# Deeper buffering of the softmax-probability tiles in a two-layer FoX/MoBA/memory attention trunk

A Trainium2 kernel in Tile, reviewed for correctness before it was run.

## The reference

~~~python
import math
import jax, jax.numpy as jnp
from jax import lax
import numpy as np
D_MODEL = 1024
BATCH = 1
SEQ = 256
DEPTH = 2
N_MIXERS = 2
N_SELF_HEADS = 12
N_MEM_HEADS = 4
HEAD_DIM = 64
SELF_WIDTH = N_SELF_HEADS * HEAD_DIM
MEM_WIDTH = N_MEM_HEADS * HEAD_DIM
MIX_WIDTH = SELF_WIDTH + MEM_WIDTH
N_MEM = 256
D_FF = -(-8 * D_MODEL // (3 * 256)) * 256
FOX_Q_BLOCK = 128
MOBA_BLOCK = 256
MOBA_TOPK = 3
MOBA_Q_CHUNK = 32
N_FOX_LAYERS = (DEPTH + 1) // 2
N_MOBA_LAYERS = DEPTH // 2
FOX_PROJ = 3 * SELF_WIDTH + N_SELF_HEADS + MEM_WIDTH
MOBA_PROJ = 3 * SELF_WIDTH + MEM_WIDTH
NEG = -1e30
RMS_EPS = 1e-6
kernel_name = "hybrid_fox_moba_memory_trunk"
def rms_norm(x, g):
    xf = x.astype(jnp.float32)
    y = xf * lax.rsqrt(jnp.mean(xf * xf, axis=-1, keepdims=True) + RMS_EPS)
    return (y * g.astype(jnp.float32)).astype(x.dtype)
def split_heads(t, n_heads):
    b, s, _ = t.shape
    return t.reshape(b, s, n_heads, HEAD_DIM).transpose(0, 2, 1, 3)
def merge_heads(t):
    b, h, s, d = t.shape
    return t.transpose(0, 2, 1, 3).reshape(b, s, h * d)
def alibi_slopes(n_heads):
    return 2.0 ** (-8.0 * jnp.arange(1, n_heads + 1, dtype=jnp.float32) / n_heads)
def fox_attention(q, k, v, log_f):
    B, H, S, Dh = q.shape
    F = jnp.cumsum(log_f, axis=-1)
    scale = Dh ** -0.5
    kpos = jnp.arange(S)
    def one_block(i):
        start = i * FOX_Q_BLOCK
        qb = lax.dynamic_slice_in_dim(q, start, FOX_Q_BLOCK, axis=2)
        Fq = lax.dynamic_slice_in_dim(F, start, FOX_Q_BLOCK, axis=2)
        tq = start + jnp.arange(FOX_Q_BLOCK)
        s = (jnp.einsum('bhqd,bhkd->bhqk', qb, k).astype(jnp.float32) * scale
             + Fq[..., :, None] - F[..., None, :])
        s = jnp.where(tq[:, None] >= kpos[None, :], s, NEG)
        p = jax.nn.softmax(s, axis=-1)
        return jnp.einsum('bhqk,bhkd->bhqd', p.astype(v.dtype), v)
    out = lax.map(one_block, jnp.arange(S // FOX_Q_BLOCK))
    return out.transpose(1, 2, 0, 3, 4).reshape(B, H, S, Dh)
def moba_attention(q, k, v, slopes):
    B, H, S, Dh = q.shape
    L = MOBA_BLOCK
    nb = -(-S // L)
    S_pad = nb * L
    K = min(MOBA_TOPK, nb)
    pad = [(0, 0), (0, 0), (0, S_pad - S), (0, 0)]
    qp, kp, vp = jnp.pad(q, pad), jnp.pad(k, pad), jnp.pad(v, pad)
    kb = kp.reshape(B, H, nb, L, Dh)
    vb = vp.reshape(B, H, nb, L, Dh)
    kmean = jnp.mean(kb.astype(jnp.float32), axis=3)
    scale = Dh ** -0.5
    blk_ids = jnp.arange(nb)
    bi = jnp.arange(B)[:, None, None, None]
    hi = jnp.arange(H)[None, :, None, None]
    sl = slopes[None, :, None, None]
    def one_chunk(c):
        start = c * MOBA_Q_CHUNK
        qc = lax.dynamic_slice_in_dim(qp, start, MOBA_Q_CHUNK, axis=2)
        tq = start + jnp.arange(MOBA_Q_CHUNK)
        own = start // L
        gate = jnp.einsum('bhqd,bhnd->bhqn', qc.astype(jnp.float32), kmean)
        gate = jnp.where(blk_ids < own, gate, NEG)
        _, idx = lax.top_k(gate, K)
        valid = idx < own
        ksel = kb[bi, hi, idx]
        vsel = vb[bi, hi, idx]
        s_sel = jnp.einsum('bhqd,bhqkld->bhqkl', qc, ksel).astype(jnp.float32) * scale
        kpos_sel = idx[..., None] * L + jnp.arange(L)
        dist_sel = (tq[None, None, :, None, None] - kpos_sel).astype(jnp.float32)
        s_sel = jnp.where(valid[..., None], s_sel - sl[..., None] * dist_sel, NEG)
        s_sel = s_sel.reshape(B, H, MOBA_Q_CHUNK, K * L)
        kown = lax.dynamic_slice_in_dim(kp, own * L, L, axis=2)
        vown = lax.dynamic_slice_in_dim(vp, own * L, L, axis=2)
        opos = own * L + jnp.arange(L)
        dist_own = (tq[:, None] - opos[None, :]).astype(jnp.float32)
        s_own = (jnp.einsum('bhqd,bhld->bhql', qc, kown).astype(jnp.float32) * scale
                 - sl * dist_own)
        s_own = jnp.where(dist_own >= 0, s_own, NEG)
        p = jax.nn.softmax(jnp.concatenate([s_sel, s_own], axis=-1), axis=-1)
        p_sel = p[..., :K * L].astype(v.dtype)
        p_own = p[..., K * L:].astype(v.dtype)
        vsel = vsel.reshape(B, H, MOBA_Q_CHUNK, K * L, Dh)
        return (jnp.einsum('bhqm,bhqmd->bhqd', p_sel, vsel)
                + jnp.einsum('bhql,bhld->bhqd', p_own, vown))
    out = lax.map(one_chunk, jnp.arange(S_pad // MOBA_Q_CHUNK))
    out = out.transpose(1, 2, 0, 3, 4).reshape(B, H, S_pad, Dh)
    return out[:, :, :S]
def memory_attention(qm, mk, mv):
    s = jnp.einsum('bhsd,bhnd->bhsn', qm, mk).astype(jnp.float32) * (HEAD_DIM ** -0.5)
    p = jax.nn.softmax(s, axis=-1)
    return jnp.einsum('bhsn,bhnd->bhsd', p.astype(mv.dtype), mv)
def setup_inputs(seed: int = 0) -> dict:
    key = jax.random.key(seed)
    ks = jax.random.split(key, 14)
    f32 = jnp.float32
    x = jax.random.normal(ks[0], (BATCH, SEQ, D_MODEL), f32)
    mem = jax.random.normal(ks[1], (BATCH, N_MEM, D_MODEL), f32)
    norm_mix = 1.0 + 0.02 * jax.random.normal(ks[2], (DEPTH, D_MODEL), f32)
    norm_mem = 1.0 + 0.02 * jax.random.normal(ks[3], (DEPTH, D_MODEL), f32)
    norm_ffn = 1.0 + 0.02 * jax.random.normal(ks[4], (DEPTH, D_MODEL), f32)
    norm_final = 1.0 + 0.02 * jax.random.normal(ks[5], (D_MODEL,), f32)
    w_in_fox = jax.random.normal(ks[6], (N_FOX_LAYERS, D_MODEL, FOX_PROJ), f32) * D_MODEL ** -0.5
    b_fgate = jax.random.uniform(ks[7], (N_FOX_LAYERS, N_SELF_HEADS), f32, 1.0, 4.0)
    w_in_moba = jax.random.normal(ks[8], (N_MOBA_LAYERS, D_MODEL, MOBA_PROJ), f32) * D_MODEL ** -0.5
    w_mem_kv = jax.random.normal(ks[9], (DEPTH, D_MODEL, 2 * MEM_WIDTH), f32) * D_MODEL ** -0.5
    w_out = jax.random.normal(ks[10], (DEPTH, MIX_WIDTH, D_MODEL), f32) * MIX_WIDTH ** -0.5
    w_gate_up = jax.random.normal(ks[11], (DEPTH, D_MODEL, 2 * D_FF), f32) * D_MODEL ** -0.5
    w_down = jax.random.normal(ks[12], (DEPTH, D_FF, D_MODEL), f32) * D_FF ** -0.5
    return {"x": x, "mem": mem, "norm_mix": norm_mix, "norm_mem": norm_mem,
            "norm_ffn": norm_ffn, "norm_final": norm_final, "w_in_fox": w_in_fox,
            "b_fgate": b_fgate, "w_in_moba": w_in_moba, "w_mem_kv": w_mem_kv,
            "w_out": w_out, "w_gate_up": w_gate_up, "w_down": w_down}
def reference(x, mem, norm_mix, norm_mem, norm_ffn, norm_final, w_in_fox, b_fgate,
              w_in_moba, w_mem_kv, w_out, w_gate_up, w_down):
    slopes = alibi_slopes(N_SELF_HEADS)
    h = x
    for i in range(DEPTH):
        xn = rms_norm(h, norm_mix[i])
        mn = rms_norm(mem, norm_mem[i])
        mkv = mn @ w_mem_kv[i]
        mk = split_heads(mkv[..., :MEM_WIDTH], N_MEM_HEADS)
        mv = split_heads(mkv[..., MEM_WIDTH:], N_MEM_HEADS)
        j = i // N_MIXERS
        if i % N_MIXERS == 0:
            proj = xn @ w_in_fox[j]
            q = split_heads(proj[..., :SELF_WIDTH], N_SELF_HEADS)
            k = split_heads(proj[..., SELF_WIDTH:2 * SELF_WIDTH], N_SELF_HEADS)
            v = split_heads(proj[..., 2 * SELF_WIDTH:3 * SELF_WIDTH], N_SELF_HEADS)
            f_logit = proj[..., 3 * SELF_WIDTH:3 * SELF_WIDTH + N_SELF_HEADS]
            qm = split_heads(proj[..., 3 * SELF_WIDTH + N_SELF_HEADS:], N_MEM_HEADS)
            log_f = jax.nn.log_sigmoid(f_logit.astype(jnp.float32)
                                       + b_fgate[j].astype(jnp.float32))
            self_out = fox_attention(q, k, v, log_f.transpose(0, 2, 1))
        else:
            proj = xn @ w_in_moba[j]
            q = split_heads(proj[..., :SELF_WIDTH], N_SELF_HEADS)
            k = split_heads(proj[..., SELF_WIDTH:2 * SELF_WIDTH], N_SELF_HEADS)
            v = split_heads(proj[..., 2 * SELF_WIDTH:3 * SELF_WIDTH], N_SELF_HEADS)
            qm = split_heads(proj[..., 3 * SELF_WIDTH:], N_MEM_HEADS)
            self_out = moba_attention(q, k, v, slopes)
        mem_out = memory_attention(qm, mk, mv)
        heads = jnp.concatenate([merge_heads(self_out), merge_heads(mem_out)], axis=-1)
        h = h + heads @ w_out[i]
        hn = rms_norm(h, norm_ffn[i])
        gu = hn @ w_gate_up[i]
        h = h + (jax.nn.silu(gu[..., :D_FF]) * gu[..., D_FF:]) @ w_down[i]
    return rms_norm(h, norm_final)
_drawn_inputs = setup_inputs
def setup_inputs(seed=0):
    import zlib
    import numpy as np
    out = dict(_drawn_inputs(seed))
    spreads = {}
    factors = {'norm_mix': 3.76, 'norm_mem': 8.0, 'norm_ffn': 2.828, 'norm_final': 2.701}
    for name, (base, spread) in spreads.items():
        noise = np.random.default_rng([zlib.crc32(name.encode()), seed]).standard_normal(out[name].shape)
        drawn = base * np.exp(spread * noise) if base else spread * noise
        out[name] = __import__('jax').numpy.asarray(drawn.astype(out[name].dtype))
    for name, factor in factors.items():
        out[name] = (out[name] * factor).astype(out[name].dtype)
    return out
~~~

## The kernel before

This version deadlocked:

~~~text
DeadlockException: Deadlock detected!
Tile xk05_1301 (needed by I-1302, InstMemset from kernel.py::257) is waiting for a slot of tag 'pair' of pool 'acts' (bufs=3); all of that tag's slots are held by xk02_1010, xk03_1026, xk04_1285.
Tile pT_m00_998 (needed by I-1000, InstTensorCopy from kernel.py::354) is waiting for a slot of tag 'probs' of pool 'acts' (bufs=3); all of that tag's slots are held by p_m01_919, p_s00_886, p_s01_977.
Tile raw19_1217 (needed by I-1218, InstDMACopy from kernel.py::159) is waiting for a slot of tag 'raw' of pool 'weights' (bufs=4); all of that tag's slots are held by raw15_716, raw16_790, raw17_930, raw18_1091.
If the tiles on a line above must be live at the same time, raise bufs= for their tag or give some of them another tag.
  line 705, in kernel: with tile.TileContext(nc) as tc:
~~~

~~~python
from contextlib import ExitStack, nullcontext
import numpy as np
import concourse.bass as bass
import concourse.tile as tile
from concourse import mybir
from concourse._compat import with_exitstack
F32 = mybir.dt.float32
F32R = mybir.dt.float32r
BF16 = mybir.dt.bfloat16
AF = mybir.ActivationFunctionType
ALU = mybir.AluOpType
AX = mybir.AxisListType
PE, DVE, ACT, POOL, SP = (getattr(mybir.EngineType, e) for e in ("PE", "DVE", "Activation", "Pool", "SP"))
P = 128
D = 1024
S = 256
NT = S // P
KD = D // P
H = 12
HM = 4
DH = 64
SW = H * DH
MW = HM * DH
DFF = 2816
FC = 256
NFC = DFF // FC
NEG = -1e30
EPS = 1e-6
UNIT = 2048
HALF = UNIT // 2
HEAD = 384
RAW = 2 * (S + SW + H)
WORK_BUFS = 7
PAIR_BUFS = 3
WARM = 12
FACTORS_AT = 2
MEM_AHEAD = 3
MEM_AT = (1, 1)
GATE_PARTS = 3
IDLE = ((7, 2, 2), (3, 2, 2))
IDLE_MEM = (1, 1)
SOFTMAX_STEPS = (2, 3)
TURN_STEPS = 2
URGENT = 75
def _slopes():
    return (2.0 ** (-8.0 * np.arange(1, H + 1, dtype=np.float32) / np.float32(H))).astype(np.float32)
def _constants():
    i = np.arange(P)
    ident = np.eye(P, dtype=np.float32)
    prefix = np.concatenate(
        [np.where(i[:, None] <= i[None, :], -1.0, 0.0), np.full((P, P), -1.0)], axis=1
    ).astype(np.float32)
    dist = i[:, None] + P - np.arange(2 * P)[None, :]
    mask = np.where(dist < 0, NEG, 0.0).astype(np.float32)
    dist = np.where(dist < 0, 3e38, dist).astype(np.float32)
    return [ident, prefix, mask, dist]
class Plan:
    def __init__(self, a):
        self.shapes, self.blocks, self.U = [], [], {}
        U = self.U
        xT = np.ascontiguousarray(a["x"][0].T)
        memT = np.ascontiguousarray(a["mem"][0].T)
        for i in range(2):
            w = a["w_in_fox"][0] if i == 0 else a["w_in_moba"][0]
            nv = SW + (H if i == 0 else 0)
            U["vf", i] = []
            for u in range(4):
                cols = w[:, 2 * SW:2 * SW + nv]
                if i == 0:
                    cols = np.concatenate([xT, cols], axis=1)
                U["vf", i].append(self.unit([cols], 2 * u, 2, 0, cols.shape[1]))
            for g in range(3):
                if g == MEM_AT[i]:
                    if i == 0:
                        U["memT", 0] = self.unit([memT], 0, KD, 0, S)
                        self.mkv(a, 0)
                    U["qm", i] = self.unit([w], 0, KD, 2 * SW + nv, MW)
                U["qk", i, g] = [self.unit([w[:, :SW], w[:, SW:]], 4 * u, 4, g * 2 * P, 2 * P) for u in range(2)]
            U["out", i] = [self.unit([a["w_out"][i]], 2 * j, 2, 0, D) for j in (3, 0, 1, 2)]
            U["gu", i], U["dn", i] = {}, {}
            wgu = a["w_gate_up"][i]
            for c in range(NFC):
                U["gu", i][c, 0] = self.gate_up(wgu, 2 * c)
                if c == NFC - 1:
                    U["gu", i][c, 1] = self.gate_up(wgu, 2 * c + 1)
                if c > 0:
                    U["dn", i][c - 1] = self.unit([a["w_down"][i]], 2 * (c - 1), 2, 0, D)
                if c < NFC - 1:
                    U["gu", i][c, 1] = self.gate_up(wgu, 2 * c + 1)
            U["dn", i][NFC - 1] = self.unit([a["w_down"][i]], 2 * (NFC - 1), 2, 0, D)
            if i == 0:
                U["memT", 1] = self.unit([memT], 0, KD, 0, S)
                self.mkv(a, 1)
    def mkv(self, a, i):
        self.U["mkv", i] = [self.unit([a["w_mem_kv"][i]], 4 * u, 4, 0, 2 * MW) for u in range(2)]
    def gate_up(self, w, f):
        w = w.reshape(KD, P, 2, DFF // P, P)[:, :, :, f]
        self.blocks.append(w.transpose(1, 2, 0, 3).reshape(-1))
        self.shapes.append((2 * KD, 1, P))
        return len(self.shapes) - 1
    def unit(self, ws, k0, nk, c0, n):
        parts = [w[k0 * P:(k0 + nk) * P, c0:c0 + n].reshape(nk, P, n) for w in ws]
        self.blocks.append(np.stack(parts, axis=2).transpose(1, 0, 2, 3).reshape(-1))
        self.shapes.append((nk, len(ws), n))
        return len(self.shapes) - 1
@with_exitstack
def trunk(ctx: ExitStack, tc: tile.TileContext, plan, stream, x, gains, norm_final, square, mem, out):
    nc = tc.nc
    cp = ctx.enter_context(tc.tile_pool(name="const", bufs=1))
    wp = ctx.enter_context(tc.tile_pool(name="weights", bufs=4))
    ap = ctx.enter_context(tc.tile_pool(name="acts", bufs=2))
    sp = ctx.enter_context(tc.tile_pool(name="small", bufs=4))
    dp = ctx.enter_context(tc.tile_pool(name="dram", bufs=1, space=bass.MemoryType.DRAM))
    pp = ctx.enter_context(tc.tile_pool(name="psum", bufs=8, space=bass.MemoryType.PSUM))
    gT = cp.tile([P, KD, 6], F32, name="gT")
    nc.scalar.dma_start(gT.rearrange("p k j -> p (k j)"), gains)
    sq = cp.tile([P, square.shape[1]], F32, name="sq")
    h = [cp.tile([P, D], F32, name=f"h{t}") for t in range(NT)]
    ident = sq[:, 0:P]
    prefix = sq[:, P:3 * P]
    mask = sq[:, 3 * P:5 * P]
    dist = sq[:, 5 * P:7 * P]
    slopes = _slopes()
    bfg = sq[:, 7 * P:7 * P + H]
    minus_half = cp.tile([P, 1], F32, name="minus_half")
    nc.gpsimd.memset(minus_half, -0.5)
    mem_t = [ap.tile([P, 2, 512], F32, tag="probs", name=f"mem{t}", bufs=3).rearrange("p a s -> p (a s)") for t in range(NT)]
    def load_x():
        for t in range(NT):
            nc.sync.dma_start(h[t], x[0, t * P:(t + 1) * P, :])
        nc.sync.dma_start(sq, square)
    def bank(name):
        return Bank(pp.tile([P, 512], F32, tag="bank", name=name))
    class Bank:
        def __init__(self, t):
            self.t, self.fresh = t, True
        def mm(self, o, lhsT, rhs, stop=False):
            nc.tensor.matmul(o, lhsT, rhs, start=self.fresh, stop=stop, skip_group_check=True)
            self.fresh = False
    U = plan.U
    raw_only = {U["memT", 0], U["memT", 1]}
    halves = [(i, j * (sh[0] // 2), sh[0] // 2) for i, sh in enumerate(plan.shapes) if i not in raw_only for j in range(2)]
    starts = np.concatenate([[0], np.cumsum([P * int(np.prod(sh)) for sh in plan.shapes])])
    ready, raws, counts = {}, {}, [0, 0]
    AHEAD, FETCH = 5, 3
    ahead = [AHEAD]
    def fetch():
        i = counts[0]
        if i == U["mkv", 0][1]:
            for t in range(NT):
                nc.sync.dma_start(mem_t[t], mem[0, t * P:(t + 1) * P, :])
        sh = plan.shapes[i]
        n = int(np.prod(sh))
        raw = wp.tile([P, RAW], F32, tag="raw", name=f"raw{i}", bufs=4)
        raws[i] = raw[:, :n].rearrange("p (a b c) -> p a b c", a=sh[0], b=sh[1])
        src = stream[int(starts[i]):int(starts[i + 1])].rearrange("(p c) -> p c", p=P)
        cuts = [0, n // 2, n] if i == 0 else [0, n]
        for c0, c1 in zip(cuts, cuts[1:]):
            yield lambda c0=c0, c1=c1: nc.sync.dma_start(raw[:, c0:c1], src[:, c0:c1])
        counts[0] += 1
    def fetch_to(n):
        while counts[0] < min(len(plan.shapes), n):
            for f in fetch():
                f()
    def split():
        i, k0, nk = halves[counts[1]]
        fetch_to(i + 1 + FETCH)
        sh = plan.shapes[i][1:]
        with_x = i in U["vf", 0]
        if with_x:
            sh = (1, sh[1] - S)
        n = nk * sh[0] * sh[1]
        hi = wp.tile([P, HALF], F32R, tag="hi", name=f"hi{i}_{k0}", bufs=7)
        lo = wp.tile([P, HALF], F32R, tag="lo", name=f"lo{i}_{k0}", bufs=7)
        src = raws[i][:, k0, 0, S:] if with_x else raws[i][:, k0:k0 + nk].rearrange("p a b c -> p (a b c)")
        for c0, c1 in ((0, HEAD), (HEAD, n)) if counts[1] == 0 else ((0, n),):
            nc.scalar.activation(hi[:, c0:c1], src[:, c0:c1], AF.Copy)
            if with_x and c0 == 0:
                split_first(i, k0)
            nc.vector.tensor_sub(lo[:, c0:c1], src[:, c0:c1], hi[:, c0:c1].bitcast(F32))
        hv, lv = (v[:, :n].rearrange("p (a b c) -> p a b c", a=nk, b=sh[0]) for v in (hi, lo))
        for kk in range(nk):
            ready[i, k0 + kk] = (hv[:, kk], lv[:, kk], counts[1])
        counts[1] += 1
    def weights(i, kk):
        while (i, kk) not in ready:
            split()
        while counts[1] < min(len(halves), ready[i, kk][2] + 1 + ahead[0]):
            split()
        return ready[i, kk][:2]
    def split_ps(hi, lo, ps, scale=None):
        if scale is None:
            nc.scalar.activation(hi, ps, AF.Copy)
            nc.vector.tensor_sub(lo, ps, hi.bitcast(F32))
        else:
            nc.scalar.activation(hi, ps, AF.Identity, scale=scale)
            nc.vector.scalar_tensor_tensor(lo, ps, scale, hi.bitcast(F32), op0=ALU.mult, op1=ALU.subtract)
    def mean_square(src, name):
        junk = ap.tile([P, D], BF16, tag="work", name=f"junk_{name}", bufs=WORK_BUFS)
        ms = sp.tile([P, 1], F32, tag="ms", name=f"ms_{name}")
        nc.scalar.activation(junk[:, :src.shape[-1]], src, AF.Square, scale=D ** -0.5, accum_out=ms)
        return ms
    def factor(src, name):
        ms = mean_square(src, name)
        return inverse_root(ms, EPS, name)
    powers = []
    def inverse_root(ms, more, name):
        me = sp.tile([P, 1], F32, tag="me", name=f"me_{name}")
        nc.vector.tensor_scalar_add(me, ms, more)
        rs = sp.tile([P, 1], F32, tag="rs", name=f"rs_{name}", bufs=8)
        powers.append(nc.gpsimd.tensor_tensor(rs, me, minus_half, op=ALU.pow).ins)
        return rs
    def spread(rs, name, scales, tag):
        b = bank(f"rsb_ps_{name}")
        for t in range(NT):
            b.mm(b.t[:, t * P:(t + 1) * P], rs[t].to_broadcast([P, P]), ident, stop=True)
        n = len(scales)
        r = ap.tile([P, n, S], F32, tag=f"rsb_{tag}", name=f"rsb_{name}", bufs=1)
        for j, v in enumerate(scales):
            nc.scalar.activation(r[:, j, :], b.t[:, :S], AF.Copy, scale=v)
        return r
    def xposed(name):
        xs = ap.tile([P, KD, 2, S], F32R, tag="x", name=f"x_{name}", bufs=2)
        return xs[:, :, 0, :], xs[:, :, 1, :], xs
    def transpose_x(src, t, half, banks):
        for j in range(4):
            b = banks[2 * half + j // 2]
            k = half * 4 + j
            nc.tensor.transpose(b.t[:, (j % 2) * S + t * P:(j % 2) * S + (t + 1) * P], src[:, k * P:(k + 1) * P], ident)
    def split_t(half, gain, dst, banks):
        for j in range(4):
            b = banks[2 * half + j // 2]
            k = half * 4 + j
            split_ps(dst[0][:, k, :], dst[1][:, k, :], b.t[:, (j % 2) * S:(j % 2 + 1) * S], gT[:, k, gain:gain + 1])
    def split_x(i, gain, dst, ks=range(KD)):
        fetch_to(i + 1)
        for k in ks:
            split_ps(dst[0][:, k, :], dst[1][:, k, :], raws[i][:, k, 0, :], gT[:, k, gain:gain + 1])
    x0 = xposed("x0")
    def split_first(i, kk):
        k = 2 * U["vf", 0].index(i) + kk
        split_ps(x0[0][:, k, :], x0[1][:, k, :], raws[i][:, kk, 0, :S], gT[:, k, 0:1])
    def tok(xs, k, t):
        return xs[0][:, k, t * P:(t + 1) * P], xs[1][:, k, t * P:(t + 1) * P]
    def prod(b, o, st, mv, stop):
        b.mm(o, st[0], mv[0])
        b.mm(o, st[1], mv[0])
        b.mm(o, st[0], mv[1], stop=stop)
    vsb = [cp.tile([P, H, DH], F32, name=f"v{t}") for t in range(NT)]
    fd = dp.tile([H, S], F32, name="fd")
    fk = cp.tile([P, H, S], F32, name="fk")
    mks = [cp.tile([P, 2, 2 * S], F32R, name=f"mk{p}") for p in range(HM // 2)]
    mvs = [cp.tile([P, HM, DH], F32, name=f"mv{t}") for t in range(NT)]
    HOME = [slice(a * DH, (a + 1) * DH) for a in range(2)]
    def no_lo(dst):
        for a in range(2):
            nc.gpsimd.memset(dst[HOME[1 - a], a, S:].bitcast(F32), 0.0)
    rs_mem = []
    rsb_mem = []
    def mem_kv(i):
        xs = xposed(f"mem{i}")
        split_x(U["memT", i], 2 + i, xs, range(MEM_AHEAD))
        yield
        kb, vb = bank(f"mk_ps{i}"), bank(f"mv_ps{i}")
        for u in range(2):
            for kk in range(4):
                wh, wl = weights(U["mkv", i][u], kk)
                k = 4 * u + kk
                mv_ = (xs[0][:, k, :], xs[1][:, k, :])
                if k + MEM_AHEAD < KD:
                    split_x(U["memT", i], 2 + i, xs, (k + MEM_AHEAD,))
                for p in range(HM // 2):
                    c = slice(p * P, (p + 1) * P)
                    prod(kb, kb.t[:, p * S:(p + 1) * S], (wh[:, 0, c], wl[:, 0, c]), mv_, k == KD - 1)
                for t in range(NT):
                    c = slice(MW, 2 * MW)
                    prod(vb, vb.t[:, t * S:(t + 1) * S], tok(xs, k, t), (wh[:, 0, c], wl[:, 0, c]), k == KD - 1)
                if kk % 2 and k < KD - 1:
                    yield
        if i == 0:
            rsb_mem.append(spread(rs_mem, "mem", (1.0,), "mem")[:, 0, :])
        mk = ap.tile([P, HM // 2, S], F32, tag="work", name=f"mk{i}", bufs=WORK_BUFS)
        nc.vector.tensor_mul(mk, kb.t.rearrange("p (a s) -> p a s", a=2), rsb_mem[0].unsqueeze(1).to_broadcast([P, 2, S]))
        for p in range(HM // 2):
            split_keys(mks[p], mk[:, p])
        for t in range(NT):
            nc.scalar.activation(mvs[t][:, :, 0:DH], vb.t[:, t * S:(t + 1) * S].rearrange("p (a d) -> p a d", d=DH),
                                 AF.Copy, scale=rs_mem[t])
        yield
    ENG = (nc.gpsimd, nc.vector)
    def split_queries(dst, q):
        for a in range(2):
            nc.scalar.activation(dst[HOME[a], a], q[HOME[a]], AF.Copy)
        for a in range(2):
            r = ENG[a].tensor_sub(dst[HOME[1 - a], a], q[HOME[a]], dst[HOME[a], a].bitcast(F32))
        return r
    def split_keys(dst, k):
        for a in range(2):
            nc.scalar.activation(dst[HOME[a], a, :S], k[HOME[a]], AF.Copy)
            nc.scalar.activation(dst[HOME[1 - a], a, :S], k[HOME[a]], AF.Copy)
        for a in range(2):
            ENG[a].tensor_sub(dst[HOME[a], a, S:], k[HOME[a]], dst[HOME[a], a, :S].bitcast(F32))
    def attend(name, xq, xk, vt, h0, idle, bias, dst, kt):
        causal = bias is not None
        nk = (1, 2) if causal else (2, 2)
        blocks = [(kk, qt) for kk in range(2) for qt in range(NT) if kk < nk[qt]]
        for _ in range(idle - 1):
            yield
        if causal:
            more = bias(h0)
        yield
        sb = [bank(f"s_{name}_{a}") for a in range(2)]
        for a in range(2):
            for qt in range(NT):
                o, q = sb[a].t[:, qt * S:(qt + 1) * S], slice(qt * P, (qt + 1) * P)
                sb[a].mm(o, xq[:, a, q], xk[:, a, :S])
                sb[a].mm(o, xq[:, a, q], xk[:, a, S:], stop=True)
        nmax = sp.tile([P, 2, NT], F32, tag="nmax", name=f"nmax_{name}")
        pr = ap.tile([P, 2, 512], F32, tag="probs", name=f"p_{name}", bufs=3)
        with tc.high_priority(offset=URGENT):
            for a in range(2):
                for qt in range(NT):
                    c = slice(qt * S, qt * S + nk[qt] * P)
                    if causal:
                        nc.vector.tensor_tensor_reduce(pr[:, a, c], sb[a].t[:, c], more[qt][:, a], scale=-1.0, scalar=-NEG,
                                                       op0=ALU.add, op1=ALU.min, accum_out=nmax[:, a, qt:qt + 1])
                    else:
                        nc.vector.tensor_reduce(nmax[:, a, qt:qt + 1], sb[a].t[:, c], axis=AX.X, op=ALU.max, negate=True)
            total = sp.tile([P, 2, NT], F32, tag="total", name=f"total_{name}")
            rc = sp.tile([P, 2, NT], F32, tag="rc", name=f"rc_{name}")
            for a in range(2):
                for qt in range(NT):
                    c, j = slice(qt * S, qt * S + nk[qt] * P), slice(qt, qt + 1)
                    src, scale = (pr[:, a, c], -1.0) if causal else (sb[a].t[:, c], 1.0)
                    nc.scalar.activation(pr[:, a, c], src, AF.Exp, bias=nmax[:, a, j], scale=scale, accum_out=total[:, a, j])
        yield
        with tc.high_priority(offset=URGENT):
            for a in range(2):
                nc.vector.reciprocal(rc[:, a], total[:, a])
                for qt in range(NT):
                    c = slice(qt * S, qt * S + nk[qt] * P)
                    nc.vector.tensor_scalar_mul(pr[:, a, c], pr[:, a, c], rc[:, a, qt:qt + 1])
        for _ in range(SOFTMAX_STEPS[causal] - 1):
            yield
        tb = [bank(f"pT_{name}_{a}") for a in range(2)]
        for a in range(2):
            for n, (kk, qt) in enumerate(blocks):
                c = qt * S + kk * P
                nc.tensor.transpose(tb[a].t[:, n * P:(n + 1) * P], pr[:, a, c:c + P], ident)
        pT = ap.tile([P, 2, 512], F32, tag="probs", name=f"pT_{name}", bufs=3)
        width = len(blocks) * P
        with tc.high_priority(offset=URGENT):
            nc.scalar.activation(pT[:, 0, :width], tb[0].t[:, :width], AF.Copy)
            nc.vector.tensor_copy(pT[:, 1, :width], tb[1].t[:, :width])
        for _ in range(TURN_STEPS):
            yield
        ob = bank(f"o_{name}")
        for a in range(2):
            ob.fresh = True
            o = ob.t[a * DH:(a + 1) * DH, :]
            ob.mm(o[:, :S], vt[0][:, h0 + a, :], pT[:, a, :S])
            ob.mm(o[:, 2 * S - width:S], vt[1][:, h0 + a, :], pT[:, a, S:width], stop=True)
        with tc.high_priority(offset=URGENT):
            split_ps(dst[0][:, kt, :], dst[1][:, kt, :], ob.t[:, :S])
        yield
    def wake_exp(src):
        one = sp.tile([P, 1], F32, tag="one", name="one", bufs=1)
        nc.scalar.activation(one, src, AF.Exp, scale=0.0)
    active = []
    mem_done = {}
    def step():
        for g in list(active):
            if next(g, "end") == "end":
                active.remove(g)
    def mixer(i, xs, rs):
        w0 = SW // 2
        nv = SW + (H if i == 0 else 0)
        cols = [(0, w0), (w0, nv - w0)]
        vb = [[bank(f"v_ps{i}{t}{c}") for c in range(2)] for t in range(NT)]
        def v_tile(k, t):
            wh, wl = weights(U["vf", i][k // 2], k % 2)
            for c in range(2):
                cs = slice(cols[c][0], cols[c][0] + cols[c][1])
                prod(vb[t][c], vb[t][c].t[:, :cols[c][1]], tok(xs, k, t), (wh[:, 0, cs], wl[:, 0, cs]), k == KD - 1)
        with tc.manual_schedule(engines={ACT, DVE}) if i == 0 else nullcontext():
            order = [(k, t) for k in range(KD) for t in range(NT)]
            if i == 1:
                order.sort(key=lambda kt: (kt[0] // 4, kt[1], kt[0]))
            for k, t in order:
                if i == 0:
                    ahead[0] = min(AHEAD, KD + 1 - k)
                v_tile(k, t)
                if i == 0 and (k, t) == (FACTORS_AT, 1):
                    rs.extend(factor(h[t_], f"x0{t_}") for t_ in range(NT))
            if i == 0:
                z = sp.tile([P, NT, H], F32, tag="z", name="z", bufs=1)
                for t in range(NT):
                    nc.vector.scalar_tensor_tensor(z[:, t], vb[t][1].t[:, w0:w0 + H], rs[t], bfg, op0=ALU.mult, op1=ALU.add)
            for t in range(NT):
                for c in range(2):
                    dst = vsb[t][:, 6 * c:6 * c + 6, 0:DH]
                    src = vb[t][c].t[:, :w0].rearrange("p (a d) -> p a d", d=DH)
                    if c == 0:
                        nc.scalar.activation(dst, src, AF.Copy, scale=rs[t])
                    else:
                        nc.vector.tensor_scalar_mul(dst, src, rs[t])
            if i == 0:
                na = sp.tile([P, NT, H], F32, tag="na", name="na", bufs=1)
                nc.vector.scalar_tensor_tensor(na, z, -1.0, z, op0=ALU.mult, op1=ALU.min)
                e = sp.tile([P, NT, H], F32, tag="e", name="e", bufs=1)
                nc.scalar.activation(e, na, AF.Exp)
                l = sp.tile([P, NT, H], F32, tag="l", name="l", bufs=1)
                nc.scalar.activation(l, e, AF.Ln, bias=1.0)
                lf = cp.tile([P, NT, H], F32, name="lf")
                nc.vector.scalar_tensor_tensor(lf, z, 0.0, l, op0=ALU.min, op1=ALU.subtract)
        ahead[0] = AHEAD
        if i == 0:
            fq = cp.tile([P, NT, H], F32, name="fq")
        def gate_sums():
            yield
            fb = bank("F_ps")
            fb.mm(fb.t[:H, 0:S], lf[:, 0], prefix)
            fb.mm(fb.t[:H, P:S], lf[:, 1], prefix[:, 0:P], stop=True)
            fr = ap.tile([P, 2, S], F32, tag="work", name="fr", bufs=WORK_BUFS)[:H, 0]
            nc.vector.tensor_copy(fr, fb.t[:H, :S])
            nc.sync.dma_start(fd, fr)
            gb = bank("Fq_ps")
            for t in range(NT):
                for u in range(t + 1):
                    gb.mm(gb.t[:, t * H:(t + 1) * H], prefix[:, (t - u) * P:(t - u + 1) * P], lf[:, u], stop=u == t)
            nc.scalar.activation(fq.rearrange("p t h -> p (t h)"), gb.t[:, :NT * H], AF.Copy)
            wake_exp(fq[:, 0, 0:1])
            yield
            yield
            for g in range(GATE_PARTS):
                hs = slice(g * (H // GATE_PARTS), (g + 1) * (H // GATE_PARTS))
                nc.sync.dma_start(fk[:, hs], fd[hs].unsqueeze(0).to_broadcast([P, H // GATE_PARTS, S]))
        def bias(h0):
            b = fk[:, h0:h0 + 2]
            if i == 1:
                return b[:, :, P:], b
            b0 = ap.tile([P, 2, P], F32, tag="bias", name=f"bias{h0}", bufs=1)
            for a in range(2):
                for t, o in ((0, b0), (1, b)):
                    with tc.issue_after(mem_done[i]):
                        nc.vector.scalar_tensor_tensor(o[:, a], b[:, a, :(t + 1) * P], fq[:, t, h0 + a:h0 + a + 1],
                                                       mask[:, P - t * P:], op0=ALU.subtract, op1=ALU.add)
            return b0, b
        if i == 1:
            wake_exp(vsb[1][:, 0, 0:1])
        hT = xposed(f"hT{i}")
        rsb = None
        def memory_heads():
            if i == 0:
                g = mem_kv(0)
                next(g)
                for j in range(4):
                    next(g)
                    step()
            qb = bank(f"qm_ps{i}")
            for k in range(KD):
                wh, wl = weights(U["qm", i], k)
                for p in range(HM // 2):
                    c = slice(p * P, (p + 1) * P)
                    prod(qb, qb.t[:, p * S:(p + 1) * S], (wh[:, 0, c], wl[:, 0, c]), (xs[0][:, k, :], xs[1][:, k, :]), k == KD - 1)
                if k == 3:
                    step()
            qm = ap.tile([P, 2, S], F32, tag="work", name=f"qm{i}", bufs=WORK_BUFS)
            nc.vector.tensor_mul(qm, qb.t.rearrange("p (a s) -> p a s", a=2), rsb[:, 0:1, :].to_broadcast([P, 2, S]))
            for p in range(HM // 2):
                xq = ap.tile([P, 2, S], F32R, tag="work", name=f"xqm{i}{p}", bufs=WORK_BUFS)
                mem_done[i] = split_queries(xq, qm[:, p]).ins
                active.append(attend(f"m{i}{p}", xq, mks[p], mvs, 2 * p, IDLE_MEM[i] + p, None, hT, 6 + p))
        for g in range(3):
            if g == MEM_AT[i]:
                memory_heads()
            with tc.manual_schedule(engines={ACT, DVE}) if g >= MEM_AT[i] and i == 0 else nullcontext():
                kb = [bank(f"qk_ps{i}{2 * g + a}") for a in range(2)]
                for k in range(KD):
                    wh, wl = weights(U["qk", i, g][k // 4], k % 4)
                    for a in range(2):
                        for s in range(2):
                            c = slice(a * P, (a + 1) * P)
                            prod(kb[a], kb[a].t[:, s * S:(s + 1) * S], (wh[:, s, c], wl[:, s, c]),
                                 (xs[0][:, k, :], xs[1][:, k, :]), k == KD - 1)
                    if k % 2:
                        step()
                if i == g == 0:
                    rs_mem.extend(factor(mem_t[t], f"mem{t}") for t in range(NT))
                if g == 0:
                    rsb = spread(rs, f"x{i}", (DH ** -0.5, 1.0), "x")
                    if i == 0:
                        active.append(gate_sums())
                for a in range(2):
                    p = 2 * g + a
                    qk = ap.tile([P, 2, S], F32, tag="work", name=f"qk{i}{p}", bufs=WORK_BUFS)
                    nc.vector.tensor_mul(qk.rearrange("p a s -> p (a s)"), kb[a].t, rsb.rearrange("p a s -> p (a s)"))
                    xq = ap.tile([P, 2, S], F32R, tag="work", name=f"xq{i}{p}", bufs=WORK_BUFS)
                    xk = ap.tile([P, 2, 2 * S], F32R, tag="pair", name=f"xk{i}{p}", bufs=PAIR_BUFS)
                    no_lo(xk)
                    split_queries(xq, qk[:, 0])
                    split_keys(xk, qk[:, 1])
                    idle = a + IDLE[i][g]
                    active.append(attend(f"s{i}{p}", xq, xk, vsb, 2 * p, idle, bias, hT, p))
        with tc.manual_schedule(engines={ACT, DVE}) if i == 0 else nullcontext():
            acc = [[bank(f"o_acc{i}{t}{c}") for c in range(2)] for t in range(NT)]
            def o_item(n, j, kk, t, halves=(0, 1)):
                k = 2 * j + kk
                wh, wl = weights(U["out", i][n], kk)
                for c in halves:
                    cs = slice(c * 512, (c + 1) * 512)
                    prod(acc[t][c], acc[t][c].t, tok(hT, k, t), (wh[:, 0, cs], wl[:, 0, cs]), n == 3 and kk == 1)
            for n, j in enumerate((3, 0, 1)):
                for kk in range(2):
                    step()
                    for t in range(NT):
                        o_item(n, j, kk, t)
            while active:
                step()
        xs2 = xposed(f"ffn{i}")
        banks = [bank(f"xT_f{i}{n}") for n in range(4)]
        for c in range(2):
            for t in range(NT):
                for kk in range(2):
                    o_item(3, 2, kk, t, (c,))
                residual(acc[t], t, (c,))
                if (c, t) == (0, 1):
                    transpose_x(h[0], 0, 0, banks)
                if (c, t) == (1, 0):
                    transpose_x(h[1], 1, 0, banks)
                    split_t(0, 4 + i, xs2, banks)
        transpose_x(h[0], 0, 1, banks)
        def late():
            transpose_x(h[1], 1, 1, banks)
            split_t(1, 4 + i, xs2, banks)
            return [factor(h[t], f"f{i}{t}") for t in range(NT)]
        return xs2, late
    def residual(acc, t, halves=(0, 1), rs=None):
        for c in halves:
            cs = slice(c * 512, (c + 1) * 512)
            if rs is None:
                nc.vector.tensor_add(h[t][:, cs], acc[c].t, h[t][:, cs])
            else:
                nc.vector.scalar_tensor_tensor(h[t][:, cs], acc[c].t, rs, h[t][:, cs], op0=ALU.mult, op1=ALU.add)
    def ffn(i, xs, late):
        acc = [[bank(f"d_acc{i}{t}{c}") for c in range(2)] for t in range(NT)]
        rs = []
        rsb = []
        operands = {}
        def gu(c, kk):
            b = [bank(f"gu{i}_{c}{kk}_{s}") for s in range(2)]
            first = (c, kk) == (0, 0)
            ks = (range(4), range(4, KD)) if first else (range(KD),)
            for n, (ks, s) in enumerate((ks_, s_) for ks_ in ks for s_ in range(2)):
                for k in ks:
                    b[s].mm(b[s].t[:, :S], weights(U["gu", i][c, kk], KD * s + k)[1][:, 0], xs[2][:, k, 0])
                for k in ks:
                    b[s].mm(b[s].t, weights(U["gu", i][c, kk], KD * s + k)[0][:, 0],
                            xs[2][:, k].rearrange("p a s -> p (a s)"), stop=k == KD - 1)
                    if first and n == k == 0:
                        rs.extend(late())
            if first:
                rsb.append(spread(rs, f"f{i}", (1.0,), "f")[:, 0])
            if kk == 0:
                operands[c] = ap.tile([P, 2, 2, S], F32R, tag="pair", name=f"h{i}_{c}", bufs=PAIR_BUFS)
            dst = operands[c][:, kk]
            gate, up = (ap.tile([P, 2, S], F32, tag="work", name=f"{n}{i}_{c}{kk}", bufs=WORK_BUFS) for n in ("gate", "up"))
            for s, v in enumerate((gate, up)):
                nc.scalar.activation(v[:, 1], b[s].t[:, S:], AF.Copy)
                nc.vector.tensor_add(v[:, 0], b[s].t[:, :S], v[:, 1])
                if s == 0:
                    nc.vector.tensor_mul(v[:, 0], v[:, 0], rsb[0])
                    nc.scalar.activation(v[:, 1], v[:, 0], AF.Silu)
            nc.vector.tensor_mul(up[:, 1], up[:, 0], gate[:, 1])
            split_ps(dst[:, 0], dst[:, 1], up[:, 1])
        def dn(c, kk, t, halves=(0, 1)):
            wh, wl = weights(U["dn", i][c], kk)
            ts = slice(t * P, (t + 1) * P)
            for n in halves:
                cs = slice(n * 512, (n + 1) * 512)
                prod(acc[t][n], acc[t][n].t, (operands[c][:, kk, 0, ts], operands[c][:, kk, 1, ts]), (wh[:, 0, cs], wl[:, 0, cs]),
                     c == NFC - 1 and kk == 1)
        for c in range(NFC):
            gu(c, 0)
            if (i, c) == (0, 0):
                for j in range(H):
                    with tc.issue_after(powers[-1]):
                        nc.gpsimd.tensor_scalar(fk[:, j], dist, -float(slopes[j]), NEG, op0=ALU.mult, op1=ALU.max)
            if 0 < c < NFC - 1:
                for kk in range(2):
                    for t in range(NT):
                        dn(c - 1, kk, t)
            gu(c, 1)
        prev, last = NFC - 2, NFC - 1
        for t, half in ((0, 0), (0, 1), (1, 0)):
            for kk in range(2):
                dn(prev, kk, t, (half,))
        if i == 1:
            with tc.manual_schedule(engines={PE, DVE, ACT, POOL, SP}):
                finish(acc, rs, operands[last], dn)
            return
        for kk in range(2):
            dn(last, kk, 0)
        residual(acc[0], 0, rs=rs[0])
        for kk in range(2):
            dn(prev, kk, 1, (1,))
        for n in range(2):
            for kk in range(2):
                dn(last, kk, 1, (n,))
            residual(acc[1], 1, (n,), rs[1])
    def finish(acc, rs, hT, dn):
        c = NFC - 1
        oo = wp.tile([P, RAW], F32, tag="raw", name="o", bufs=4)
        o = [oo[:, t * D:(t + 1) * D] for t in range(NT)]
        first, second = slice(0, 512), slice(512, D)
        ms = []
        for n, cs in enumerate((first, second)):
            for kk in range(2):
                dn(c, kk, 0, (n,))
            residual(acc[0], 0, (n,), rs[0])
            ms.append(mean_square(h[0][:, cs], f"f0{n}"))
            nc.vector.tensor_mul(o[0][:, cs], h[0][:, cs], gfin[:, cs])
        more = sp.tile([P, 1], F32, tag="more", name="more0")
        nc.vector.tensor_scalar_add(more, ms[0], EPS)
        rf = inverse_root(ms[1], more, "f0")
        for kk in range(2):
            dn(c, kk, 1, (0,))
        residual(acc[1], 1, (0,), rs[1])
        ms = mean_square(h[1][:, first], "f10")
        nc.vector.tensor_mul(o[1][:, first], h[1][:, first], gfin[:, first])
        for kk in range(2):
            dn(c - 1, kk, 1, (1,))
        residual(acc[1], 1, (1,), rs[1])
        for cs in (first, second):
            nc.scalar.activation(o[0][:, cs], o[0][:, cs], AF.Copy, scale=rf)
        nc.sync.dma_start(out[0, 0:P, :], o[0])
        more = sp.tile([P, 1], F32, tag="more", name="more1")
        nc.vector.tensor_scalar_add(more, ms, EPS)
        for c0 in (512, 768):
            e, cs = bank(f"last{c0}"), slice(c0, c0 + FC)
            for kk in range(2):
                wh, wl = weights(U["dn", 1][c], kk)
                prod(e, e.t[:, :FC], (hT[:, kk, 0, P:], hT[:, kk, 1, P:]), (wh[:, 0, cs], wl[:, 0, cs]), kk == 1)
            nc.vector.scalar_tensor_tensor(h[1][:, cs], e.t[:, :FC], rs[1], h[1][:, cs], op0=ALU.mult, op1=ALU.add)
        junk = ap.tile([P, 512], F32, tag="work", name="junk_f11", bufs=WORK_BUFS)
        me = sp.tile([P, 1], F32, tag="me", name="me_f1")
        nc.vector.tensor_tensor_reduce(junk, h[1][:, second], h[1][:, second], scale=1.0 / D, scalar=more,
                                       op0=ALU.mult, op1=ALU.add, accum_out=me)
        rf = sp.tile([P, 1], F32, tag="rs", name="rs_f1", bufs=8)
        nc.gpsimd.tensor_tensor(rf, me, minus_half, op=ALU.pow)
        nc.vector.scalar_tensor_tensor(o[1][:, second], h[1][:, second], rf, gfin[:, second], op0=ALU.mult, op1=ALU.mult)
        nc.scalar.activation(o[1][:, first], o[1][:, first], AF.Copy, scale=rf)
        nc.sync.dma_start(out[0, P:S, second], o[1][:, second])
        nc.scalar.dma_start(out[0, P:S, first], o[1][:, first])
    woken = sp.tile([P, 1], F32, tag="woken", name="woken", bufs=1)
    nc.scalar.activation(woken, minus_half, AF.Copy)
    fetch_to(4)
    load_x()
    with tc.manual_schedule(engines={PE, SP}):
        warm = ap.tile([P, 512], BF16, tag="work", name="warm", bufs=WORK_BUFS)
        nc.gpsimd.memset(warm, 0.0)
        for mk in mks:
            no_lo(mk)
        wb = bank("warm_ps")
        for _ in range(WARM):
            wb.mm(wb.t, warm[:, :P], warm, stop=True)
        xs = x0
        rs = []
        for i in range(2):
            xs2, rs2 = mixer(i, xs, rs)
            if i == 1:
                gfin = wp.tile([P, RAW], F32, tag="raw", name="gfin", bufs=4)[:, :D]
                nc.sync.dma_start(gfin, norm_final.rearrange("(o d) -> o d", o=1).to_broadcast([P, D]))
            ffn(i, xs2, rs2)
            if i == 0:
                g = mem_kv(1)
                next(g)
                next(g)
                next(g)
                xs = xposed("x1")
                banks = [bank(f"xT_x{n}") for n in range(4)]
                for half in range(2):
                    for t in range(NT):
                        transpose_x(h[t], t, half, banks)
                    split_t(half, 1, xs, banks)
                rs = [factor(h[t], f"x1{t}") for t in range(NT)]
                for _ in g:
                    pass
def kernel(**inputs):
    import concourse.bacc as bacc
    from concourse.bass_utils import run_bass_kernel_spmd
    a = {name: np.asarray(v) for name, v in inputs.items()}
    plan = Plan(a)
    square = np.concatenate(_constants() + [np.repeat(a["b_fgate"], P, axis=0)], axis=1)
    gains = np.concatenate([a["norm_mix"], a["norm_mem"], a["norm_ffn"]])
    gains = gains.reshape(6, KD, P).transpose(2, 1, 0).reshape(P, KD * 6)
    arrays = {
        "stream": np.concatenate(plan.blocks), "x": a["x"], "gains": gains,
        "norm_final": a["norm_final"], "square": square, "mem": a["mem"],
    }
    arrays = {f"in_{name}": np.ascontiguousarray(v) for name, v in arrays.items()}
    nc = bacc.Bacc("TRN2", target_bir_lowering=False, num_devices=1)
    args = [nc.dram_tensor(name, v.shape, mybir.dt.from_np(v.dtype), kind="ExternalInput").ap() for name, v in arrays.items()]
    args.append(nc.dram_tensor("out_0", (1, S, D), F32, kind="ExternalOutput").ap())
    with tile.TileContext(nc) as tc:
        trunk(tc, plan, *args)
    r = run_bass_kernel_spmd(nc, [arrays], core_ids=[0])
    return r.results[0]["out_0"]
~~~

## The change

The attention pairs run as generators that are stepped between projection matmuls, so several heads hold their probability tile `p_*` or its transpose `pT_*` at the same time. The earlier version gave the `probs` tag three slots, and the schedule stopped with `p_s00`, `p_m01` and `p_s01` live while `pT_m00` wanted a fourth. This version gives the tag four slots at all three places that allocate from it, the two `mem` staging tiles included. The staggering of the heads, the arithmetic and the weight stream stay as they were.

~~~diff
--- before.py
+++ after.py
@@ -123,9 +123,9 @@
     slopes = _slopes()
     bfg = sq[:, 7 * P:7 * P + H]
     minus_half = cp.tile([P, 1], F32, name="minus_half")
     nc.gpsimd.memset(minus_half, -0.5)
-    mem_t = [ap.tile([P, 2, 512], F32, tag="probs", name=f"mem{t}", bufs=3).rearrange("p a s -> p (a s)") for t in range(NT)]
+    mem_t = [ap.tile([P, 2, 512], F32, tag="probs", name=f"mem{t}", bufs=4).rearrange("p a s -> p (a s)") for t in range(NT)]
     def load_x():
         for t in range(NT):
             nc.sync.dma_start(h[t], x[0, t * P:(t + 1) * P, :])
         nc.sync.dma_start(sq, square)
@@ -315,9 +315,9 @@
                 o, q = sb[a].t[:, qt * S:(qt + 1) * S], slice(qt * P, (qt + 1) * P)
                 sb[a].mm(o, xq[:, a, q], xk[:, a, :S])
                 sb[a].mm(o, xq[:, a, q], xk[:, a, S:], stop=True)
         nmax = sp.tile([P, 2, NT], F32, tag="nmax", name=f"nmax_{name}")
-        pr = ap.tile([P, 2, 512], F32, tag="probs", name=f"p_{name}", bufs=3)
+        pr = ap.tile([P, 2, 512], F32, tag="probs", name=f"p_{name}", bufs=4)
         with tc.high_priority(offset=URGENT):
             for a in range(2):
                 for qt in range(NT):
                     c = slice(qt * S, qt * S + nk[qt] * P)
@@ -346,9 +346,9 @@
         for a in range(2):
             for n, (kk, qt) in enumerate(blocks):
                 c = qt * S + kk * P
                 nc.tensor.transpose(tb[a].t[:, n * P:(n + 1) * P], pr[:, a, c:c + P], ident)
-        pT = ap.tile([P, 2, 512], F32, tag="probs", name=f"pT_{name}", bufs=3)
+        pT = ap.tile([P, 2, 512], F32, tag="probs", name=f"pT_{name}", bufs=4)
         width = len(blocks) * P
         with tc.high_priority(offset=URGENT):
             nc.scalar.activation(pT[:, 0, :width], tb[0].t[:, :width], AF.Copy)
             nc.vector.tensor_copy(pT[:, 1, :width], tb[1].t[:, :width])
~~~

## The check

The check is the build for the chip, then a run in the instruction-level simulator with its race detector on. The run must end, and the outputs must be finite and agree with the reference within bounds. The ways it can end:

A. it passes
B. a data race: two accesses to the same memory (SBUF, PSUM or DRAM) that nothing orders, a PSUM bank conflict among them
C. a semaphore race: a wait that different increments can meet, or an increment or clear that is not ordered with a wait and can change what the wait sees
D. deadlock or hang: instructions wait on each other for ever, whether the build finds the cycle, the simulator stops, or the run times out
E. NaN or inf turns up in an output or on the way
F. wrong values: finite, but they differ from the reference by more than the check allows
G. a read of memory that was never written or still holds another tile's data, or an access out of bounds
H. the build refuses the kernel: no space, an operand or instruction that the hardware rules do not allow, or a check of the builder such as low-precision accumulation
I. the chip stops the program with an error

## The review, before the run

**Old deadlock.** In layer 0 the first writes of `probs` run `mem0, mem1, p_m00, p_s00, p_m01, p_s01, pT_m00, pT_m01, pT_s00, pT_s01, p_s02, p_s03`. By step count, `m00` does QK at step 7 and transposes at step 9. `s00` does QK at 8 and transposes at 11. `m01` does QK at 8 and transposes at 10. `s01` does QK at 9 and transposes at 12.

With three slots, `pT_m00` waits for `p_m01`. The scaling of `p_m01` comes later on the in-order DVE, so the wait closes a cycle.

With four slots, `pT_m00` takes the slot that `p_m00` gives up after its transposes. `pT_m01` takes that of `p_m01`, and `pT_s00` takes that of `p_s00`. From step 11 on, the second product of `m00` frees one more. The peak is four. Layer 1 has the same order (QK of `m10`, `s10`, `m11`, `s11` at steps 3, 4, 4, 5), so four suffices there too.

**The other two waits in the message.** `xk05` needs `xk02`, whose QK is at step 12, before `xk05` is traced. `raw19` needs the splits of `raw15`. Both were downstream of `pT_m00` and clear with it.

**PSUM, eight banks.** Only the two `kb` banks, the two banks of `mem_kv`, the `qm_ps` bank, or the four `o_acc` banks, stay live across steps. The worst step is 16: 4 `o_acc` + 2 `pT_s03` + 2 `s_s04` = 8. Each step's banks are drained by work emitted in that same step. Safe.

**Other tags.** `bias` has one slot, and each `b0` is consumed by the reduce of its own pair before the next pair's write in DVE order. `x` has two: x0 and mem0, then hT0, ffn0, mem1, x1, hT1, ffn1. `hi`/`lo` waits point at PE work that comes before the matmuls that read the new tile. Safe.

**Values.** In causal heads `pr[:, a, 128:256]` is neither written nor read. `o[:, 2 * S - width:S]` pairs columns 128:256 with key block 1. `ob.fresh = True` is per 64-partition half, hence different quadrants. Mask, sign and log-sigmoid agree with the reference.

**SBUF space, bytes per partition.** Every SBUF pool is entered on the same `ExitStack` and lives to the end, so the pools add up. Tiles are padded to 32 bytes.

- const: gT 192, sq (908 floats) 3648, h 8192, minus_half 32, v 6144, fk 12288, mk 8192, mv 2048, lf and fq 192. Sum 40928.
- weights: raw 4 × 8288 = 33152, hi 7 × 4096, lo 7 × 4096. Sum 90496.
- acts: probs 4 × 4096 = 16384, work 7 × 2048 = 14336, rsb 4096, x 2 × 16384 = 32768, bias 1024, pair 3 × 4096 = 12288. Sum 80896.
- small: ms, me, nmax, total, rc, more 6 × 128, rs 256, z/na/e/l 384, one and woken 64. Sum 1472.

The total is 213792. The Trainium skill's SBUF page gives 224 KiB active less a 16 KiB descriptor scratch, about 208 KiB, which is 212992. The demand is over by about 800 bytes.

The version before stood at 209696 and had 3296 bytes spare. One more 4096-byte slot does not fit in that. No other tag was reduced to pay for it.

The margin is thin. Without the 32-byte padding the sum is about 212940, only just inside. A somewhat larger usable limit would also let it through, and then nothing found above would stop it.

The place that deserves the least trust is `bufs=4` on the three `probs` tiles, against the sum of the pools.

Chances: A 26%, B 1%, C 1%, D 6%, E 1%, F 2%, G 1%, H 61%, I 1%.

Forecast: H

## The result

The version was refused by the build.

~~~text
ValueError: Not enough space for pool "small" with 1.4375 kb per partition, max_allocated=0 in MemoryType.SB. There was 0.5 kb per partition left
  Pool allocated at kernel.py:112
  line 706, in kernel: trunk(tc, plan, *args)
~~~

## The repair

A later version passed the same check. Against the failing version:

~~~diff
--- before.py
+++ after.py
@@ -560,7 +560,7 @@
                     if first and n == k == 0:
                         rs.extend(late())
             if first:
-                rsb.append(spread(rs, f"f{i}", (1.0,), "f")[:, 0])
+                rsb.append(spread(rs, f"f{i}", (1.0,), "x")[:, 0])
             if kk == 0:
                 operands[c] = ap.tile([P, 2, 2, S], F32R, tag="pair", name=f"h{i}_{c}", bufs=PAIR_BUFS)
             dst = operands[c][:, kk]
~~~

## Why

The three edits raise the `probs` tag from `bufs=3` to `bufs=4`. A slot of that tag holds `[P, 2, 512]` in F32, which is 4096 bytes per partition. The pool `acts` grows by exactly that much, and nothing else in the change shrinks.

All four SBUF pools are entered one after another on the same `ExitStack`, in the order `const`, `weights`, `acts`, `small`. They stay open to the end of `trunk`, so their sizes add up. In bytes per partition, with each tile padded to 32:

- `const`: 40928.
- `weights`: `raw` 33152, `hi` and `lo` 28672 each, together 90496.
- `acts`: `probs` 16384, `work` 14336, the three `rsb_` tags 1024 + 2048 + 1024, `x` 32768, `bias` 1024, `pair` 12288, together 80896.
- `small`: 1472, which is the tool's 1.4375 kb.

The first three come to 212320. The tool then finds 0.5 kb, or 512 bytes, left for `small`, which is 960 bytes too few. The pool named in the message is the last SBUF pool entered, and the change does not touch it. The growth is in `acts`.

With three slots, 512 + 4096 = 4608 bytes would have been left, so `small` fitted with 3136 to spare. That agrees with the earlier run. It reached the deadlock report at `with tile.TileContext(nc) as tc:`, while the space error comes out of the call `trunk(tc, plan, *args)` inside that block.

The repair changes one argument. `spread(rs, f"f{i}", (1.0,), "f")` becomes `"x"`, so the tile moves from the tag `rsb_f` to `rsb_x`. The slot of `rsb_x` is sized by `[P, 2, S]` at 2048 bytes, and the `f` tile needs 1024, so it fits. The tag `rsb_f` disappears and `acts` shrinks by 1024. That covers the 960 missing bytes with 64 over.

This removes the shortage itself and does not silence a check. Sharing one slot with `bufs=1` needs lifetimes that do not overlap, and the code order gives that:

- `rsb_x0` is written at `g == 0` of the first mixer and last read by the `qk` product of `g == 2`.
- `rsb_f0` is written in `gu(0, 0)` of `ffn(0)` and last read in that `ffn`'s final `gu`.
- `rsb_x1` is written after that, in the second mixer, and `rsb_f1` after its last read.

The tile under `rsb_mem` could not join this chain. `rsb_mem[0]` is read again by `mem_kv(1)`, after `ffn(0)`, so it lives across `rsb_f0`.

The repaired version keeps `bufs=4` at all three `probs` sites and passes. So the four slots stayed, and with them the reported deadlock did not return.

Not settled: the tile sum plus the 512 bytes left gives a budget of 212832, which is 160 bytes under 208 KiB (212992). Whether those bytes are reserved elsewhere or lost to alignment is not shown. Nor does anything printed explain `max_allocated=0`.

## On a chip

The build stops before any program exists, so nothing reaches the chip in this form. The demand of 213792 bytes is below the 224 KiB of active SBUF per partition that the Trainium skill's SBUF page gives, but above what remains once 16 KiB is set aside for DMA descriptor scratch. Whether running into that scratch would do harm here is not shown: this kernel issues its DMAs only from `nc.sync` and `nc.scalar`.

## The review in hindsight

The review named the cause and the letter. The deciding step was to add up every SBUF pool instead of the changed tag alone, and to end at "One more 4096-byte slot does not fit in that. No other tag was reduced to pay for it." Its figure of 1472 for `small` is the tool's 1.4375 kb exactly.

One side remark does not hold. "Without the 32-byte padding the sum is about 212940, only just inside" takes the full 212992 as usable. The tool's 512 bytes left, on top of 212320, put the budget at 212832 by the same count, so the unpadded sum would also be about 108 over. The shortage is 960 bytes, not "about 800". The tile shapes in the code do not show that difference; only the tool message does.

## What to carry to other kernels

When a deadlock over slots is answered by raising `bufs=`, multiply the slot size by the number added and set it against what all SBUF pools open at the same time already take, padding included. The pool named in a space error can be the last SBUF pool entered, not the one that grew. If the room is missing, look for single-slot tags whose tiles are written and last read in disjoint stretches of the code, and see whether they can share one tag; the shared slot adds waits, so check the order of first writes and last reads for a new deadlock. When the sum lies within a few hundred bytes of the documented limit, do not count on all of that limit: here the tile sum and the bytes the tool had left came to 160 bytes less than 208 KiB.
